# A change to a kernel

A Trainium2 kernel in raw Bass. Each change is traced through the code before it is run; then its result is given, and at the end why.

## The inputs

From the reference program:

~~~python
D_MODEL = 1024
BATCH = 1
SEQ = 512
DEPTH = 1
DEC_BATCH = 8
DEC_SEQ = 4
PAST_LEN = 2048
PAGE_SIZE = 128
HEAD_DIM = 64
N_Q_HEADS = 16
N_KV_HEADS = 2
GQA_GROUP = N_Q_HEADS // N_KV_HEADS
WINDOW = 128
ROPE_THETA = 10000.0
POOL_WIDTH = D_MODEL
POOL_WINDOWS = (2, 4, 8, 16)
N_POOL_GROUPS = len(POOL_WINDOWS)
POOL_GROUP_WIDTH = POOL_WIDTH // N_POOL_GROUPS
POOL_STATE_LEN = max(POOL_WINDOWS) - 1
N_EXPERT_GROUPS = 4
EXPERTS_PER_GROUP = 8
N_EXPERTS = N_EXPERT_GROUPS * EXPERTS_PER_GROUP
TOP_K_INNER = 2
D_EXPERT = 512
MOE_BLOCK = 128
RMS_EPS = 1e-6
Q_W = N_Q_HEADS * HEAD_DIM
KV_W = N_KV_HEADS * HEAD_DIM
OFF_K = Q_W
OFF_V = OFF_K + KV_W
OFF_U = OFF_V + KV_W
OFF_GA = OFF_U + POOL_WIDTH
OFF_GP = OFF_GA + D_MODEL
IN_W = OFF_GP + D_MODEL
kernel_name = 'hybrid_swa_sink_pool_hmoe_step'
_drawn_inputs = setup_inputs
def setup_inputs(seed: int = 0) -> dict:
    key = jax.random.key(seed)
    ks = jax.random.split(key, 24)
    L = DEPTH
    C = POOL_GROUP_WIDTH
    nrm = lambda k, shape, scale: jax.random.normal(k, shape, jnp.float32) * scale
    return {
        'x_prompt': nrm(ks[0], (BATCH, SEQ, D_MODEL), 1.0),
        'x_sample': nrm(ks[1], (DEC_BATCH, DEC_SEQ, D_MODEL), 1.0),
        'cache_k': nrm(ks[2], (L, DEC_BATCH, WINDOW, N_KV_HEADS, HEAD_DIM), 1.0),
        'cache_v': nrm(ks[3], (L, DEC_BATCH, WINDOW, N_KV_HEADS, HEAD_DIM), 1.0),
        'state_pool': nrm(ks[4], (L, DEC_BATCH, POOL_STATE_LEN, POOL_WIDTH), 1.0),
        'norm_mix_g': 1.0 + nrm(ks[5], (L, D_MODEL), 0.05),
        'w_in': nrm(ks[6], (L, D_MODEL, IN_W), D_MODEL ** -0.5),
        'q_norm_g': 1.0 + nrm(ks[7], (L, HEAD_DIM), 0.05),
        'k_norm_g': 1.0 + nrm(ks[8], (L, HEAD_DIM), 0.05),
        'attn_sinks': nrm(ks[9], (L, N_Q_HEADS), 1.0),
        'w_attn_branch': nrm(ks[10], (L, Q_W, D_MODEL), Q_W ** -0.5),
        'pool_mix_w': nrm(ks[11], (L, N_POOL_GROUPS, C, C), C ** -0.5),
        'pool_scale': 1.0 + nrm(ks[12], (L, POOL_WIDTH), 0.1),
        'w_pool_branch': nrm(ks[13], (L, POOL_WIDTH, D_MODEL), POOL_WIDTH ** -0.5),
        'w_out': nrm(ks[14], (L, D_MODEL, D_MODEL), D_MODEL ** -0.5),
        'norm_ffn_g': 1.0 + nrm(ks[15], (L, D_MODEL), 0.05),
        'w_route_group': nrm(ks[16], (L, D_MODEL, N_EXPERT_GROUPS), D_MODEL ** -0.5),
        'b_route_group': nrm(ks[17], (L, N_EXPERT_GROUPS), 0.01),
        'w_route_expert': nrm(ks[18], (L, D_MODEL, N_EXPERTS), D_MODEL ** -0.5),
        'b_route_expert': nrm(ks[19], (L, N_EXPERTS), 0.01),
        'w_expert_gate': nrm(ks[20], (L, N_EXPERTS, D_MODEL, D_EXPERT), D_MODEL ** -0.5),
        'w_expert_up': nrm(ks[21], (L, N_EXPERTS, D_MODEL, D_EXPERT), D_MODEL ** -0.5),
        'w_expert_down': nrm(ks[22], (L, N_EXPERTS, D_EXPERT, D_MODEL), D_EXPERT ** -0.5),
    }
def setup_inputs(seed=0):
    import zlib
    import numpy as np
    out = dict(_drawn_inputs(seed))
    spreads = {}
    factors = {'q_norm_g': 3.873, 'attn_sinks': 4.606, 'b_route_group': 6.363, 'b_route_expert': 5.149}
    for name, (base, spread) in spreads.items():
        noise = np.random.default_rng([zlib.crc32(name.encode()), seed]).standard_normal(out[name].shape)
        drawn = base * np.exp(spread * noise) if base else spread * noise
        out[name] = __import__('jax').numpy.asarray(drawn.astype(out[name].dtype))
    for name, factor in factors.items():
        out[name] = (out[name] * factor).astype(out[name].dtype)
    return out
~~~

## The kernel

This version passes the check below. Parts that the changes do not touch are left out, as marked.

~~~python
from contextlib import ExitStack
import numpy as np
import concourse.bass as bass
from concourse import mybir
ALU = mybir.AluOpType
ACT = mybir.ActivationFunctionType
AX_X = mybir.AxisListType.X
F32 = mybir.dt.float32
BF16 = mybir.dt.bfloat16
U32 = mybir.dt.uint32
I32 = mybir.dt.int32
P = 128
D = 1024
KD = D // P
SEQ = 512
DEC_B, DEC_S = 8, 4
DEC = DEC_B * DEC_S
T = SEQ + DEC
NT = 5
ROWS = [P, P, P, P, DEC]
# ... lines 21 to 23 left out
NKV, NI = 2, 8
# ... lines 25 to 31 left out
NE = NG * EG
DE = 512
JX, JH = D // P, DE // P
C = 64
ROWS_SORTED = 2 * T
NOV = (ROWS_SORTED - 1) // C
# ... lines 38 to 43 stand in the diff
ORDER = [4, 0, 1, 2, 3]
UP = 16
USEG = UP + DEC_S
UW = UP + SEQ + DEC_B * USEG
CONST = {}
_at = 0
for _name, _n in (("ident", 128), ("cos", NT * 32), ("sin", NT * 32), ("dec_mask", 4 * 160),
# ... lines 51 to 56 left out
def constants():
# ... lines 58 to 63 left out
    for row in range(P):
        bb, s = row // 64, row % DEC_S
# ... lines 66 to 93 left out
def above(eng, sem, value):
    if isinstance(value, int) and value <= 0:
        return
    eng.wait_ge(sem, value)
def build(nc, a, o):
    with ExitStack() as ctx:
        def sb(name, shape, dt=F32):
            return ctx.enter_context(nc.sbuf_tensor(name, shape, dt))
        def sem(name):
            return ctx.enter_context(nc.semaphore(name))
# ... lines 104 to 114 left out
        r_bias = sb("r_bias", [P, NG + NE])
        stat = sb("stat", [P, 3, NT])
# ... lines 117 to 123 stand in the diff
                return v
            names = "abcd"[:len(shape)]
            return v.rearrange(f"p ({' '.join(names)}) -> p {' '.join(names)}", **dict(zip(names, shape)))
        def area(at, *shape):
            n = int(np.prod(shape))
            assert at + n <= ARENA
            return split(arena[:, at:at + n], shape)
        hT = area(0, KD, T)
        kT = area(48768, T)
        win_sum = [area(49312 + s * UW, UW) for s in range(2)]
        hU = area(7616, KD, T)
        mixedT = area(7616, KD, T)
        pooledT = area(15232, KD, T)
        gp = merged = pooledT
        qT = area(19584, KD, T)
        attnT = qT
        uT = area(27200, KD, UW)
# ... lines 141 to 160 left out
        ones_f = area(14400, P)
# ... lines 162 to 172 left out
        x_dec = const[:, CONST["cos"][0]:CONST["cos"][0] + D]
        SPLITS = 44160
        split_rows = split(area(SPLITS, 3 * 3 * D // 2).bitcast(BF16), (3, 3, D))
        split_dec = area(SPLITS + 3 * 3 * D // 2, D // 2).bitcast(BF16)
        last_rows = area(49280, D)
# ... lines 178 to 183 left out
        dec_x2T = area(51328, KD, DEC)
        SCRATCH, SCRATCH_END = 52352, 52608
# ... lines 186 to 191 stand in the diff
        y_rows = [area(50304, D)[64 * s:64 * s + C, :] for s in range(2)]
        xT = [area(13888 + s * 512, JX, C) for s in range(2)]
# ... lines 194 to 208 left out
        list_i = sb("list_i", [C, NE], U32)
# ... lines 210 to 214 left out
        ps = ctx.enter_context(nc.psum_tensor("ps", [P, 8, 512], F32))
# ... lines 216 to 221 stand in the diff
        g_in = sem("g_in")
# ... lines 223 to 229 stand in the diff
        kv_rest = sem("kv_rest")
# ... lines 231 to 248 left out
        c11_taken = sem("c11_taken")
# ... lines 250 to 254 left out
        c22_taken = sem("c22_taken")
# ... lines 256 to 262 stand in the diff
        dve_own = sem("dve_own")
        ssq_ready = sem("ssq_ready")
# ... lines 265 to 309 left out
        dec_written = sem("dec_written")
        half_moved = [sem(f"half_moved{b}") for b in range(4)]
        last_written = sem("last_written")
        item_ready = sem("item_ready")
        chunk_in = [sem(f"chunk_in{s}") for s in range(N_CHUNK)]
        last_up = [sem(f"last_up{j}") for j in range(JX // 2)]
# ... lines 316 to 318 left out
        lower_ready = sem("lower_ready")
# ... lines 320 to 325 stand in the diff
        ga_used = sem("ga_used")
# ... lines 327 to 345 left out
        def kind(n):
# ... lines 347 to 389 left out
        def take_probsT(eng, copy, k):
            eng.wait_ge(pT_ready, k + 1)
            above(eng, o_ready, turns[k][0])
            copy(probsT[k % 4], ps[:, 4 - 4 * (k % 2), :]).then_inc(pT_taken[k % 2], 1)
# ... lines 394 to 415 left out
        LAST = 2 * NT - 2
        def x_half(h):
            return last_rows[:, h // LAST * 512:(h // LAST + 1) * 512] if h % 4 == 0 else x_halves[(h - 1) % 4]
        def half_cols(v, h):
            j, c = half_of(h)
            t = ORDER[j]
            return v[t * P:(t + 1) * P, c * 512:(c + 1) * 512]
        SPLIT_HALVES = [h for h in range(LAST) if h == 0 or h % 4]
        def high_words(v):
            return v.bitcast(BF16).rearrange("p (n two) -> p two n", two=2)[:, 1, :]
        def split_parts(h):
            j, c = half_of(h)
            if h == 0:
                own = slice(0, DEC)
                return [(x_dec[own, cols], rest[DEC * n:DEC * (n + 1), :], split_dec[own, cols], split_dec[DEC:2 * DEC, cols],
# ... lines 431 to 436 stand in the diff
        def up_no(e, h):
# ... lines 438 to 443 left out
        def w_up(n):
            return area(CHUNK_AT[n % N_CHUNK], JX // 2, 2, DE)
        def w_down(n):
            return area(CHUNK_AT[n % N_CHUNK], JH, D)
        PIECES = 4
# ... lines 449 to 452 left out
        def piece(n, q):
            rows = area(CHUNK_AT[n % N_CHUNK], PIECES, 4096 // PIECES)[:, q]
            part, e = chunk_of[n]
            if part < 2:
                return rows, a["w_gu"][expert_at(e), part][:, q].rearrange("p u n -> p (u n)")
# ... lines 458 to 466 stand in the diff
            def k_major(v):
# ... lines 468 to 484 left out
            sp.dma_start(x_first[3], a["x"][3 * P:SEQ, :]).then_inc(x_in[3], 16)
            for q in range(4):
                sp.dma_start(x_first[4][DEC * q:DEC * (q + 1), :], a["x"][SEQ:, :]).then_inc(x_in[4], 16)
# ... lines 488 to 500 left out
            sp.dma_start(uT[:, :, UP + SEQ:], a["state_T"]).then_inc(state_in, 16)
# ... lines 502 to 524 left out
            sp.dma_start(x_dec[0:DEC, :], a["x"][SEQ:, :]).then_inc(x_dec_in, 16)
            for h in range(1, 5):
                sp.dma_start(x_half(h), half_cols(a["x"], h)).then_inc(half_in[h - 1], 16)
            sp.dma_start(x_half(LAST), half_cols(a["x"], LAST)).then_inc(last_half_in, 16)
            def load_chunk(n):
                part, e = chunk_of[n]
                if part < 2:
                    sp.dma_start(w_up(n), a["w_gu"][expert_at(e), part]).then_inc(chunk_in[n % N_CHUNK], 16)
# ... lines 533 to 538 left out
            sp.wait_ge(out_ready, half_no(NT - 1, 0) + 1)
            load_chunk(EARLY)
# ... lines 541 to 546 stand in the diff
                part, e = chunk_of[n - N_CHUNK]
                if in_pieces(n):
                    for q in range(PIECES):
                        if q < PIECES - 1:
                            sp.wait_ge(first_pieces, part * (PIECES - 1) + q + 1)
                        else:
                            sp.wait_ge((ga_used, gu_ready)[part], 1)
                        rows, source = piece(n, q)
                        sp.dma_start(rows, source).then_inc(chunk_in[n % N_CHUNK], 16)
                    continue
                sp.wait_ge((ga_used, gu_ready, dn_ready)[part], e + 1)
                if n == up_no(NE - 1, 1):
                    for j in range(JX // 2):
# ... lines 560 to 568 left out
            with sp.If(n_item > 0):
                with sp.Fori(0, n_item) as i:
                    expert = sp.value_load(item_i[0:1, bass.ds(i, 1)], min_val=0, max_val=NE - 1)
                    for h in range(2):
                        sp.dma_start(w_up(h), a["w_gu"][bass.ds(expert, 1), h].squeeze(0)).then_inc(chunk_in[h], 16)
                    sp.dma_start(w_down(2), a["w_ed"][bass.ds(expert, 1)].squeeze(0)).then_inc(chunk_in[2], 16)
# ... lines 575 to 577 left out
                sp.wait_ge(y_out[s], 16 * (NE // 2))
        @block.gpsimd
# ... lines 580 to 591 stand in the diff
            pool.dma_start(o["us"], a["state"][:, DEC_S:, :]).then_inc(nu_out, 16)
            pool.wait_ge(rot_ready, NT)
# ... lines 594 to 596 left out
            pool.dma_start(o["ks"][:, WIN - DEC_S:, :], k_rows[0:DEC, 4, :]).then_inc(kv_out, 16)
            pool.dma_start(o["vs"][:, WIN - DEC_S:, :], v_rows[0:DEC, 4, :]).then_inc(kv_out, 16)
            pool.wait_ge(ssq_ready, NT)
            pool.memset(uT[:, :, 0:UP], 0.0).then_inc(zeros_set, 1)
            pool.wait_ge(c12_act, 4)
# ... lines 602 to 617 stand in the diff
                    pool.wait_ge(rest_ready, h)
                    pool.dma_start(x_half(h + 3), half_cols(a["x"], h + 3)).then_inc(half_moved[h - 2], 16)
            def add_y(index, s):
                pool.indirect_dma_start(
# ... lines 622 to 633 stand in the diff
                add_y(list_i[:, e:e + 1], e % 2)
            pool.wait_ge(item_ready, 1)
# ... lines 636 to 648 left out
        def _(act):
            def copy(out, in_):
                return act.activation(out, in_, ACT.Copy)
            act.wait_ge(zeros_set, 1)
# ... lines 653 to 660 left out
            for n in range(3 * NT):
                u, t = n // NT, tile_of[n]
                r, s, bank = ROWS[t], n % 2, 4 + n % 4
# ... lines 664 to 668 left out
                above(act, rot_ready, n - 1)
                parts = 1 if t < NT - 1 else 2 if u == 0 else 4
                m = w // parts
                for q in range(parts):
                    ins = act.activation(z_sq[s][0:r, q * m:(q + 1) * m], ps[q * r:(q + 1) * r, bank, 0:m], ACT.Square,
                                         scale=stat[q * r:(q + 1) * r, 2, t:t + 1])
                ins.then_inc(z_sq_ready, 1)
# ... lines 676 to 682 stand in the diff
                                       scale=stat[rows, 2, t:t + 1])
                for q in range(parts):
                    ins = act.activation(z_raw[s][0:r, q * m:(q + 1) * m], ps[q * r:(q + 1) * r, bank, 0:m], ACT.Copy,
# ... lines 686 to 690 left out
            def keep_p1(n):
                act.wait_ge(prod_ready, done[(n, "1")])
                above(act, c21_taken, min(n - 1, 12))
                above(act, unit_merged, n - 1 - 12)
                copy(kept[n % 2][0], ps[:, banks(n)[0], 0:HALF]).then_inc(p1_kept, 1)
            def keep_u2(n):
                act.wait_ge(prod_ready, done[(n, "6")])
                copy(kept[n % 2][1], ps[:, banks(n)[0], 0:HALF]).then_inc(u2_kept, 1)
            def keep_u4(n):
# ... lines 700 to 702 left out
                copy(kept[n % 2][0], ps[:, banks(n)[0], 0:HALF]).then_inc(u4_kept, 1)
            def take_c12(n):
                m, bank = tiles_of(n)[0], banks(n)[0]
                act.wait_ge(prod_ready, done[(n, "3")])
                if kind(n) == U:
# ... lines 708 to 710 left out
                    copy(split(uT[:, m, UP + SEQ:], (DEC_B, USEG))[:, :, UP:],
                         split(ps[:, bank, SEQ - HALF:HALF], (DEC_B, DEC_S))).then_inc(c12_act, 1)
# ... lines 713 to 720 left out
                copy(out, ps[:, bank, 0:HALF]).then_inc(c12_act, 1)
# ... lines 722 to 744 left out
            def take_heads(i):
                act.wait_ge(o_ready, i + 1)
                if i == DECODE:
                    out = attnT[:, :, SEQ:].rearrange("p i (b s) -> p b i s", s=DEC_S)
                    copy(out, split(ps[:, 5, 0:256], (DEC_B, NI, DEC_S))).then_inc(o_taken, 1)
                    return
                b, g = group(i)[0:2]
                copy(attnT[:, 4 * g:4 * g + 4, b * P:(b + 1) * P], split(ps[:, 5, :], (4, P))).then_inc(o_taken, 1)
# ... lines 753 to 800 left out
            def gate_a(m):
                act.wait_ge(c12_act, 8)
                act.wait_ge(c21_taken, 8)
                act.activation(uT[:, m, 0:T], uT[:, m, 0:T], ACT.Sigmoid).then_inc(sig_ga, 1)
# ... lines 805 to 839 left out
            def take_turned(h):
                act.wait_ge(turned, h + 1)
                above(act, logit_ready, h - 1)
                if h == 0:
                    copy(dec_x2T, split(ps[:, 4, 0:KD * DEC], (KD, DEC))).then_inc(x2T_taken, 1)
                    return
                copy(x2T[(h - 1) % 2], split(ps[:, 4, :], (4, P))).then_inc(x2T_taken, 1)
# ... lines 847 to 870 left out
            def take_hidT(e, s):
                act.wait_ge(hidT_ready, e + 1)
                copy(hidT[s], split(ps[:, 4, s * JH * C:(s + 1) * JH * C], (JH, C))).then_inc(hidT_taken, 1)
            def do_silu(e, s, scale):
                act.wait_ge(gu_ready, e + 1)
                if isinstance(e, int) and e == 0:
# ... lines 877 to 880 left out
            def take_y(e, s, turn):
                act.wait_ge(dn_ready, e + 1)
# ... lines 883 to 898 stand in the diff
                s = e % 2
                take_hidT(e - 1, 1 - s)
                if e == NE - 1:
# ... lines 902 to 908 stand in the diff
            act.wait_ge(item_ready, 1)
            n_item = act.value_load(n_item_i[0:1, 0:1], min_val=0, max_val=NOV)
# ... lines 911 to 917 stand in the diff
        @block.vector
        def _(dve):
            own = [0]
            def link(ins):
                own[0] += 1
                ins.then_inc(dve_own, 1)
                dve.wait_ge(dve_own, own[0])
# ... lines 925 to 964 left out
                dve.tensor_copy(before_bf, cc("before"))
# ... lines 966 to 1055 left out
            def take_c11(n):
# ... lines 1057 to 1060 left out
                if kind(n) == U:
                    tt(uT[:, m, UP:UP + HALF], y, p1, ALU.add).then_inc(c11_taken, 1)
                elif kind(n) == GA:
                    dve.wait_ge(nu_out, 16 * 3)
                    dve.wait_ge(pooled_ready, m + 2)
                    tt(uT[:, m, 0:HALF], y, p1, ALU.add).then_inc(c11_taken, 1)
# ... lines 1067 to 1081 left out
            def take_c22(n):
# ... lines 1083 to 1086 left out
                if kind(n) == U:
# ... lines 1088 to 1090 left out
                    tt(split(uT[:, m, UP + SEQ:], (DEC_B, USEG))[:, :, UP:], split(xx[:, SEQ - HALF:], (DEC_B, DEC_S)),
                       split(y[:, SEQ - HALF:], (DEC_B, DEC_S)), ALU.add).then_inc(c22_taken, 1)
                elif kind(n) == GA:
                    tt(uT[:, m, HALF:T], xx, y, ALU.add).then_inc(c22_taken, 1)
# ... lines 1095 to 1100 left out
            def take_c12(n):
                m, bank, p1 = tiles_of(n)[0], banks(n)[0], kept[n % 2][0]
# ... lines 1103 to 1109 left out
                tt(p1, uT[:, m, HALF:T], value, ALU.mult).then_inc(c12_dve, 1)
                dve.wait_ge(c12_dve, n - 11)
                tt(merged[:, m, HALF:], gp[:, m, HALF:], p1, ALU.add)
            def take_c21(n):
# ... lines 1114 to 1117 left out
                if kind(n) == U:
                    tt(uT[:, m, UP:UP + HALF], y, u2, ALU.add).then_inc(c21_taken, 1)
                elif kind(n) == GA:
                    tt(uT[:, m, 0:HALF], y, u2, ALU.add).then_inc(c21_taken, 1)
# ... lines 1122 to 1127 left out
            def pool_block(m):
# ... lines 1129 to 1148 left out
                tt(out[:, 0:16], out[:, 0:16], u[:, UP:UP + 16], ALU.subtract).then_inc(pooled_ready, 1)
# ... lines 1150 to 1167 left out
            def normalise(i, v):
# ... lines 1169 to 1175 left out
                s, w, cols = (i + 1) % 2, group(i)[2], slice(4 * v, 4 * v + 4)
# ... lines 1177 to 1187 left out
            dve.wait_ge(z_ready, 3 * NT)
            dve.wait_ge(rotT_taken, NT)
            dve.tensor_copy(kcT[:, :, P:], kT[:, SEQ:].unsqueeze(1).to_broadcast((P, DEC_B, DEC))).then_inc(own_keys, 1)
            dve.wait_ge(state_in, 16)
            dve.wait_ge(zeros_set, 5)
            def take_mixes(*ms):
                for m in ms:
                    dve.wait_ge(mix_ready, 2 * m + 2)
                    ts(mixedT[:, m, HALF:], ps[:, 7, 0:HALF], p_scale[:, m:m + 1], None, ALU.mult).then_inc(mix_taken[1], 1)
            for i in range(N_GROUP):
# ... lines 1198 to 1201 left out
                if n is None:
# ... lines 1203 to 1208 left out
                if n is None:
# ... lines 1210 to 1253 left out
            def add_out(j, c):
# ... lines 1255 to 1257 left out
                if h == 0:
                    dve.wait_ge(x_dec_in, 16)
                    for q, cols in enumerate(slice(at, at + D // 4) for at in range(0, D, D // 4)):
                        ins = tt(x_dec[0:r, cols], ps[DEC * q:DEC * (q + 1), 0, 0:D // 4], x_dec[0:r, cols], ALU.add)
                else:
                    if h < 5:
                        dve.wait_ge(half_in[h - 1], 16)
# ... lines 1265 to 1271 stand in the diff
                k = SPLIT_HALVES.index(h)
                dve.wait_ge(x2_ready, h + 1)
                above(dve, parts_taken, k)
# ... lines 1275 to 1281 left out
            def half_mean(j):
# ... lines 1283 to 1285 left out
                ts(half_ms[0:r, t:t + 1], ssq[0:r, 0, t:t + 1], 1.0 / D, EPS, ALU.mult, ALU.add).then_inc(half_ms_ready, 1)
# ... lines 1287 to 1332 left out
            def first_hots(j):
                out = hot[:, :, j, :] if j < NT - 1 else hot_last
                tt(out, across(cc("place"), 2), over(mark[:, j, 0:2], C), ALU.is_equal).then_inc(hot_ready, 1)
            def one_hots(s, marks):
# ... lines 1337 to 1344 stand in the diff
                r = ROWS[t]
# ... lines 1346 to 1349 left out
                if j == 0:
                    for n in range(1, 3):
                        ins = dve.tensor_copy(mark[n * DEC:(n + 1) * DEC, 0, :], mark[0:DEC, 0, :])
# ... lines 1353 to 1401 left out
            def take_x(e, s):
                dve.wait_ge(xe_ready, e + 1)
                tt(xT[s], split(ps[:, x_bank(s), :], (JX, C)), over(g_ffn[:], C), ALU.mult).then_inc(xe_taken, 1)
# ... lines 1405 to 1408 left out
            def take_y(e, s, turn):
                dve.wait_ge(dn_ready, e + 1)
                above(dve, y_out[s], 16 * turn)
                dve.sem_inc(passed, 1)
                dve.tensor_copy(y_rows[s][0:C, 0:512], ps[0:C, 6 + s, :]).then_inc(y_taken[0], 1)
            def column(table, e):
# ... lines 1415 to 1422 stand in the diff
                if not last:
                    take_x(e + 1, 1 - s)
                if not last and (not isinstance(e, int) or e > 0):
# ... lines 1426 to 1445 left out
            def last_items():
# ... lines 1447 to 1461 left out
                link(tt(item[:, 1, :], item[:, 1, :], steps, ALU.mult))
# ... lines 1463 to 1469 stand in the diff
            dve.wait_ge(gexp_ready, 1)
# ... lines 1471 to 1476 left out
            link(tt(w_second, w_first, e_exp, ALU.mult))
# ... lines 1478 to 1485 stand in the diff
            dve.wait_ge(weights_listed, 1)
# ... lines 1487 to 1491 left out
            base_written(dve)
# ... lines 1493 to 1542 left out
        def _(pe):
            mm, transpose = pe.matmul, pe.transpose
            def rotT(n):
# ... lines 1546 to 1551 left out
                if u == 0:
                    transpose(ps[:, n % 2, 0:r], k_rows[0:r, t, :], ident[0:r, 0:r]).then_inc(rotT_ready, 1)
# ... lines 1554 to 1563 left out
            for n in range(3 * NT):
                u, t = n // NT, tile_of[n]
                r, w, bank = ROWS[t], (256 if u == 0 else 512), 4 + n % 4
# ... lines 1567 to 1572 left out
                above(pe, z_taken, n - 3)
                if t == NT - 1:
                    ins = quarters_product(bank, hU, slot(u, KD, w), w // 4)
                else:
                    for k in range(KD):
# ... lines 1578 to 1580 left out
                        ins = mm(ps[0:r, bank, 0:w], hU[:, k, t * P:t * P + r], slot(u, KD, w)[:, k, :],
# ... lines 1582 to 1584 left out
                    rotT(n - 2)
                if n % NT == NT - 1:
# ... lines 1587 to 1593 stand in the diff
                        ins = mm(ps[:, 2 + j // 4, (j % 4) * P:(j % 4) * P + m], ones_f[0:m, :], r_diag[0:m, j * P:j * P + m],
                                 start=True, stop=True)
# ... lines 1596 to 1598 left out
            def product(n, q):
                (x_bank, y_bank), e, last = banks(n), entry(n), before_it(n)
                left, right = FACTORS[q]
                if q == "1":
# ... lines 1603 to 1612 left out
                    elif kind(last) < POOL:
                        pe.wait_ge(c12_act, last + 1)
                    else:
                        pe.wait_ge(c12_dve, last - 11)
                    if n == 16:
                        pe.wait_ge(o_taken, N_GROUP)
                elif q == "2":
                    if n == 0:
                        pe.wait_ge(z_taken, 3 * NT)
                    elif last is not None:
                        pe.wait_ge(c21_taken, last + 1)
                elif q == "6":
                    pe.wait_ge(p1_kept, n + 1)
                    pe.wait_ge(sums_ready, 4 * n + 4)
                    pe.wait_ge(tsum_ready, (4, 4, 4, 8, 12)[kind(n)])
# ... lines 1628 to 1656 left out
            def scores(i):
# ... lines 1658 to 1660 left out
                if i == DECODE:
                    pe.wait_ge(cache_in, 32)
                    pe.wait_ge(own_keys, 1)
                    for v in range(NKV):
                        rows = slice(64 * v, 64 * v + 64)
# ... lines 1666 to 1673 left out
                for j in range(4):
                    for v in range(NKV):
                        rows = slice(64 * v, 64 * v + 64)
# ... lines 1677 to 1679 left out
            def probsT_turn(k):
# ... lines 1681 to 1686 left out
                for j in range(4):
                    if i == DECODE:
                        rows = d_probs[:, 2 * kb + j // 2, (j % 2) * P:(j % 2 + 1) * P]
                    else:
                        rows = split(probs[(i + 1) % 2][:, 0:8 * w], (NKV, 4, w))[:, v, j, kb * P:(kb + 1) * P]
                    ins = transpose(ps[:, 4 - 4 * (k % 2), j * P:(j + 1) * P], rows, ident)
                ins.then_inc(pT_ready, 1)
            def mixed_values(i):
                above(pe, o_taken, i)
                if i == DECODE:
                    for g in range(4):
# ... lines 1698 to 1700 left out
                        for v in range(NKV):
                            rows = slice(64 * v, 64 * v + 64)
# ... lines 1703 to 1711 left out
                for kb in range(len(tiles)):
                    for v in range(NKV):
                        k, rows = first_turn[i] + v * len(tiles) + kb, slice(64 * v, 64 * v + 64)
# ... lines 1715 to 1783 left out
            def turn(h):
# ... lines 1785 to 1793 left out
            def route(h):
# ... lines 1795 to 1807 left out
                for k in ks:
                    rows = dec_x2T[:, k, :] if h == 0 else x2T[(h - 1) % 2][:, k % 4, :]
# ... lines 1810 to 1846 left out
            def select(s, js, bank=0):
                for j in js:
                    t = ORDER[j]
                    for j, n in SELECT[j]:
                        r = 3 * DEC if j == 0 else P
                        rows = split_dec if j == 0 else split_rows[:, t, n, :] if j < NT - 1 else last_rows
                        places = hot[:, s, j, :] if j < NT - 1 else hot_last[:, s, :]
                        for c in range(2):
# ... lines 1855 to 1863 stand in the diff
            route(2 * NT - 2)
            tile_list(NT - 2)
            pe.wait_ge(hot_ready, NT - 1)
            pe.wait_ge(parts_taken, len(SPLIT_HALVES))
            pe.wait_ge(lower_ready, len(SPLIT_HALVES))
            pe.wait_ge(ssq2_ready, LAST + 1)
# ... lines 1870 to 1872 left out
            pe.wait_ge(hot_ready, NT)
            select(0, (NT - 1,)).then_inc(picked, 1)
# ... lines 1875 to 1881 left out
                ins.then_inc(list_ready, 1)
# ... lines 1883 to 1894 stand in the diff
                    pieces = h == 1 and isinstance(e, int) and e == NE - 1
# ... lines 1896 to 1898 left out
                    for jj in range(JX // 2):
                        if pieces:
                            pe.wait_ge(last_up[jj], 16)
                        j = h * (JX // 2) + jj
                        mm(ps[0:C, 2 + s, :], xT[s][:, j, :], w[:, jj, 1, :], start=j == 0, stop=j == JX - 1)
                        ins = mm(ps[64:64 + C, 2 + s, :], xT[s][:, j, :], w[:, jj, 0, :], start=j == 0, stop=j == JX - 1)
                        if isinstance(e, int) and e == 0 and jj < PIECES - 1:
                            ins.then_inc(first_pieces, 1)
                    ins.then_inc(used, 1)
            def turn_hid(e, s):
                before_transposing(hid_ready, e + 1)
                rows, own = split(hid, (JH, P)), slice(0, C)
                for j in range(JH):
                    ins = transpose(ps[:, 4, (s * JH + j) * C:(s * JH + j + 1) * C], rows[:, j, :], ident[own, own])
                ins.then_inc(hidT_ready, 1)
            def down(e, s, n, more, between=None):
                pieces = isinstance(e, int) and e == NE - 1
# ... lines 1916 to 1918 left out
                for q in range(2):
# ... lines 1920 to 1943 stand in the diff
            ins.then_inc(count_ready, 1)
            down(0, 0, down_no(0), 0, 2)
            for e in range(2, NE):
                s = e % 2
                turn_hid(e - 1, 1 - s)
                if e == NE - 1:
# ... lines 1950 to 1956 stand in the diff
            filled = -(-3 * NE // N_CHUNK)
# ... lines 1958 to 1960 left out
            with pe.If(n_item > 0):
# ... lines 1962 to 1969 stand in the diff
def kernel(x_prompt, x_sample, cache_k, cache_v, state_pool, norm_mix_g, w_in, q_norm_g, k_norm_g, attn_sinks,
# ... lines 1971 to 1976 left out
    by_column = [w_cols[:, :, U_OFF:GA_OFF], w_cols[:, :, GA_OFF:GP_OFF], w_cols[:, :, GP_OFF:],
                 f(w_pool_branch)[0].reshape(KD, P, D).transpose(1, 0, 2),
                 f(w_attn_branch)[0].reshape(NKV, NI, HD, D).transpose(0, 2, 1, 3).reshape(P, KD, D)]
    arrays = {
        "x": np.concatenate([f(x_prompt).reshape(SEQ, D), f(x_sample).reshape(DEC, D)]),
        "cache_k": f(cache_k).reshape(DEC_B, WIN, P), "cache_v": f(cache_v).reshape(DEC_B, WIN, P),
        "cache_kT": f(cache_k).reshape(DEC_B, WIN, P).transpose(2, 0, 1),
        "state": f(state_pool).reshape(DEC_B, PAST_U, D),
        "state_T": np.pad(f(state_pool).reshape(DEC_B, PAST_U, KD, P).transpose(3, 2, 0, 1),
# ... lines 1986 to 1998 left out
        "w_gu": np.stack([f(w_expert_up)[0].reshape(NE, 2, JX // 2, P, DE), f(w_expert_gate)[0].reshape(NE, 2, JX // 2, P, DE)],
                         axis=4).transpose(0, 1, 3, 2, 4, 5),
# ... lines 2001 to 2022 left out
~~~

## The check

Each version is built for the chip and then run in the instruction-level simulator with its race detector on. The run must end, and the outputs must be finite and agree with the reference within bounds. A version can fail by a data race, a semaphore race, a deadlock, NaN or inf, wrong values, a read of memory that it has not written, or a refusal by the build. The simulator fills memory that was never written with NaN and refuses most reads of bytes that still belong to an earlier tile. The race detector takes semaphore waits and drains, with what follows from them, as order. Queue order serves between TensorE's matmuls and transposes, except in the row-tile case below; on another engine it does not order a compute instruction's write after an earlier compute instruction's read, whatever the distance. It also counts as data races, when nothing orders them, two engines on one PSUM bank and 32-partition quadrant, reads included; two matmuls from different row tiles of one tiling mode into one bank and quadrant; and two Pool instructions in which different Q7 cores both read or both write the same 16 partitions, the cores being counted from each operand's start partition. A wait on an engine's compute instruction covers its earlier compute instructions. Most reads of SBUF or PSUM bytes last written under another tensor's name are refused, padding included.

## Change 1, to the kernel above

~~~diff
--- before.py
+++ after.py
@@ -38,6 +38,7 @@
 NOBODY = 1024
 N_CHUNK = 10
 BIAS = 4096
+GATHERED = range(2, 9)
 UNROLL = 10
 MASKED = -1.0e30
 NEVER = -3.0e38
@@ -117,7 +118,7 @@
         z_stat = sb("z_stat", [P, 2, 3, 8])
         a_stat = sb("a_stat", [P, 2, 4, 8])
         d_stat = sb("d_stat", [P, 4, 4])
-        ARENA = 53152
+        ARENA = 54016
         arena = sb("arena", [P, ARENA])
         def split(v, shape):
             if len(shape) == 1:
@@ -186,6 +187,7 @@
         hot = split(area(52608, 2 * (NT - 1) * C // 2).bitcast(BF16), (2, NT - 1, C))
         hot_last = area(52864, 2, C)
         mark_tmp = area(52992, NT, NE)
+        x_rows = [area(52992, D)[64 * s:64 * s + C, :] for s in range(2)]
         CHUNK_AT = [8192] + [19584 + 4096 * c for c in range(6)] + [0, 4096, 15488]
         EARLY = 7
         x_picked = [area(51328 + 512 * s, 512) for s in range(2)]
@@ -216,6 +218,7 @@
         def cc(name, *shape):
             at, n = CONST[name]
             return split(const[:, at:at + n], shape or (n,))
+        x2_rows = nc.dram_tensor("x2_rows", (T, D), F32, kind="Internal").ap()
         ident = cc("ident")
         before_bf, ones_bf = (cbf[:, n * P:(n + 1) * P] for n in range(2))
         ident_in = sem("ident_in")
@@ -223,7 +226,6 @@
         xT_in = [sem(f"xT_in{t}") for t in range(NT)]
         xT_rest = sem("xT_rest")
         hT_first = sem("hT_first")
-        ones_set = sem("ones_set")
         rstd_ready = sem("rstd_ready")
         diag_ready = sem("diag_ready")
         rb_ready = sem("rb_ready")
@@ -256,7 +258,6 @@
         unit_merged = sem("unit_merged")
         sig_ga = sem("sig_ga")
         sig_gp = sem("sig_gp")
-        u_dec_copied = sem("u_dec_copied")
         w_used = sem("w_used")
         zeros_set = sem("zeros_set")
         act_own = sem("act_own")
@@ -320,6 +321,7 @@
         hot_ready = sem("hot_ready")
         picked = sem("picked")
         x_staged = sem("x_staged")
+        x_full = [sem(f"x_full{s}") for s in range(2)]
         item_own = sem("item_own")
         xe_ready = sem("xe_ready")
         xe_taken = sem("xe_taken")
@@ -431,6 +433,10 @@
                          split_dec[2 * DEC:3 * DEC, cols]) for n, cols in enumerate((slice(0, 512), slice(512, D)))]
             upper, middle, lower = (split_rows[:, ORDER[j], n, c * 512:(c + 1) * 512] for n in range(3))
             return [(x_half(h), rest, upper, middle, lower)]
+        SELECTED = [e for e in range(NE) if e not in GATHERED]
+        N_SELECTED = len(SELECTED)
+        def turn_of(e):
+            return SELECTED.index(e) if isinstance(e, int) else e - len(GATHERED)
         SELECT = [[(0, 0)]] + [[(j, n) for n in range(3)] for j in range(1, NT - 1)] + [[(NT - 1, 0)]]
         def x_bank(s):
             return (1, 5)[s]
@@ -458,9 +464,9 @@
             return rows, a["w_ed"][expert_at(e)][:, q]
         def base_written(eng):
             for b in range(4):
-                eng.wait_ge(half_moved[b], 48 if b < 3 else 16)
-            eng.wait_ge(last_written, 16)
-            eng.wait_ge(dec_written, 16)
+                eng.wait_ge(half_moved[b], 80 if b < 3 else 32)
+            eng.wait_ge(last_written, 32)
+            eng.wait_ge(dec_written, 32)
         block = ctx.enter_context(nc.Block())
         @block.sync
         def _(sp):
@@ -541,6 +547,7 @@
             sp.wait_ge(out_ready, LAST + 1)
             load_chunk(EARLY + 1)
             sp.wait_ge(x2_ready, LAST + 1)
+            sp.dma_start(half_cols(x2_rows, LAST), x_half(LAST)).then_inc(last_written, 16)
             sp.dma_start(half_cols(o["y"], LAST), x_half(LAST)).then_inc(last_written, 16)
             load_chunk(N_CHUNK - 1)
             for n in range(N_CHUNK, 3 * NE):
@@ -580,12 +587,11 @@
         def _(pool):
             pool.memset(eps[:], EPS).then_inc(zeros_set, 1)
             pool.wait_ge(zeros_set, 1)
-            pool.memset(ones_f, 1.0).then_inc(ones_set, 1)
-            pool.wait_ge(ones_set, 1)
+            pool.memset(ones_f, 1.0).then_inc(zeros_set, 1)
             for q in range(1, 4):
-                pool.wait_ge(zeros_set, q)
+                pool.wait_ge(zeros_set, q + 1)
                 pool.memset(v_rows[32 * q:32 * q + 32, 4, :], 0.0).then_inc(zeros_set, 1)
-            pool.wait_ge(zeros_set, 4)
+            pool.wait_ge(zeros_set, 5)
             pool.wait_ge(z_ready, NT)
             pool.dma_start(o["ks"][:, 0:WIN - DEC_S, :], a["cache_k"][:, DEC_S:, :]).then_inc(kv_out, 16)
             pool.dma_start(o["vs"][:, 0:WIN - DEC_S, :], a["cache_v"][:, DEC_S:, :]).then_inc(kv_out, 16)
@@ -602,16 +608,18 @@
             pool.wait_ge(c21_taken, 4)
             pool.dma_start(o["up_T"], uT[:, :, UP + SEQ - UP:UP + SEQ]).then_inc(nu_out, 16)
             pool.tensor_copy(split(u_decT.rearrange("p k n -> p (k n)"), (KD, DEC_B, DEC_S)),
-                             uT[:, :, UP + SEQ:].rearrange("p k (b u) -> p k b u", b=DEC_B)[:, :, :, UP:]).then_inc(u_dec_copied, 1)
-            pool.wait_ge(u_dec_copied, 1)
+                             uT[:, :, UP + SEQ:].rearrange("p k (b u) -> p k b u", b=DEC_B)[:, :, :, UP:]).then_inc(zeros_set, 1)
+            pool.wait_ge(zeros_set, 7)
             pool.dma_start(o["us_T"], u_decT).then_inc(nu_out, 16)
             pool.wait_ge(x2_ready, 1)
+            pool.dma_start(x2_rows[SEQ:, :], x_dec[0:DEC, :]).then_inc(dec_written, 16)
             pool.dma_start(o["y"][SEQ:, :], x_dec[0:DEC, :]).then_inc(dec_written, 16)
             for h in range(1, LAST):
                 pool.wait_ge(x2_ready, h + 1)
+                pool.dma_start(half_cols(x2_rows, h), x_half(h)).then_inc(half_moved[(h - 1) % 4], 16)
                 pool.dma_start(half_cols(o["y"], h), x_half(h)).then_inc(half_moved[(h - 1) % 4], 16)
                 if 1 < h < 5:
-                    pool.wait_ge(half_moved[h - 2], 16)
+                    pool.wait_ge(half_moved[h - 2], 32)
                     pool.wait_ge(turned, h)
                     pool.wait_ge(ssq2_ready, h)
                     pool.wait_ge(parts_taken, h)
@@ -622,12 +630,19 @@
                     out=o["y"], out_offset=bass.IndirectOffsetOnAxis(ap=index, axis=0),
                     in_=y_rows[s][0:C, :], in_offset=None, compute_op=ALU.add,
                     bounds_check=T - 1, oob_is_err=False).then_inc(y_out[s], 16)
-            pool.wait_ge(dec_written, 16)
-            for bb in range(4):
-                pool.wait_ge(half_moved[bb], 48 if bb < 3 else 16)
-            pool.wait_ge(last_written, 16)
+            def gather_x(e):
+                pool.indirect_dma_start(
+                    out=x_rows[e % 2][0:C, :], out_offset=None, in_=x2_rows,
+                    in_offset=bass.IndirectOffsetOnAxis(ap=list_i[:, e:e + 1], axis=0),
+                    bounds_check=T - 1, oob_is_err=False).then_inc(x_full[e % 2], 16)
+            base_written(pool)
             pool.wait_ge(rows_listed, 1)
+            for e in GATHERED[0:2]:
+                gather_x(e)
             for e in range(NE):
+                if e + 4 in GATHERED[2:]:
+                    pool.wait_ge(xe_ready, e + 3)
+                    gather_x(e + 4)
                 for q in range(2):
                     pool.wait_ge(y_taken[q], e + 1)
                 above(pool, y_out[(e + 1) % 2], 16 * ((e + 1) // 2))
@@ -676,7 +691,7 @@
                 if u == 0 and t < NT - 1:
                     act.activation(v_rows[:, t, :], ps[:, bank, P:2 * P], ACT.Copy, scale=stat[:, 2, t:t + 1])
                 elif u == 0:
-                    act.wait_ge(zeros_set, 4)
+                    act.wait_ge(zeros_set, 5)
                     for v in range(NKV):
                         rows = slice(64 + 32 * v, 96 + 32 * v)
                         act.activation(v_rows[0:r, t, HD * v:HD * (v + 1)], ps[rows, bank, 0:HD], ACT.Copy,
@@ -883,16 +898,20 @@
                 above(act, y_out[s], 16 * turn)
                 act.sem_inc(passed, 1)
                 copy(y_rows[s][0:C, 512:1024], ps[64:64 + C, 6 + s, :]).then_inc(y_taken[1], 1)
-            def stage_x(e, s, bank=0):
-                act.wait_ge(picked, e + 1)
-                above(act, xe_ready, e - 1)
-                copy(x_picked[s], ps[:, bank, :]).then_inc(x_staged, 1)
+            def stage_x(turn, free, bank=0, s=None):
+                act.wait_ge(picked, turn + 1)
+                above(act, xe_ready, free)
+                copy(x_picked[turn % 2 if s is None else s], ps[:, bank, :]).then_inc(x_staged, 1)
+            def stage(e):
+                turn = SELECTED.index(e)
+                stage_x(turn, SELECTED[turn - 2] + 1)
             stage_x(0, 0)
-            stage_x(1, 1, 3)
+            stage_x(1, 0, 3)
             do_silu(0, 0, root_of(0))
             take_hidT(0, 0)
             do_silu(1, 1, root_of(1))
-            stage_x(2, 0)
+            if 2 in SELECTED:
+                stage(2)
             base_written(act)
             take_y(0, 0, 0)
             for e in range(2, NE):
@@ -902,7 +921,8 @@
                     take_y(e - 1, 1 - s, (e - 1) // 2)
                 do_silu(e, s, root_of(e))
                 if e + 1 < NE:
-                    stage_x(e + 1, 1 - s)
+                    if e + 1 in SELECTED:
+                        stage(e + 1)
                     take_y(e - 1, 1 - s, (e - 1) // 2)
             take_hidT(NE - 1, 1)
             take_y(NE - 1, 1, NE // 2 - 1)
@@ -911,7 +931,7 @@
             with act.If(n_item > 0):
                 with act.Fori(0, n_item) as i:
                     act.wait_ge(rows_listed, i + 2)
-                    stage_x(i + NE, 0)
+                    stage_x(i + N_SELECTED, i + NE, s=0)
                     do_silu(i + NE, 0, item_list_w[0:C, 1:2])
                     take_hidT(i + NE, 0)
                     take_y(i + NE, 0, i + NE // 2)
@@ -1265,7 +1285,7 @@
                     elif h == LAST:
                         dve.wait_ge(last_half_in, 16)
                     else:
-                        dve.wait_ge(half_moved[(h - 1) % 4], 32)
+                        dve.wait_ge(half_moved[(h - 1) % 4], 48)
                     ins = tt(x_half(h), ps[:, out_bank(h), :], x_half(h), ALU.add)
                 ins.then_inc(x2_ready, 1)
             def split_half(h):
@@ -1337,8 +1357,8 @@
                 tt(hot[:, s], across(cc("place"), NT - 1), marks[:, 0:NT - 1].to_broadcast((P, NT - 1, C)), ALU.is_equal)
                 tt(hot_last[:, s:s + 1, :], across(cc("place"), 1), marks[:, NT - 1:].to_broadcast((P, 1, C)), ALU.is_equal)\
                     .then_inc(hot_ready, 1)
-            def hot_places(e, s):
-                dve.wait_ge(picked, e - 1)
+            def hot_places(e, turn, s):
+                dve.wait_ge(picked, turn - 1)
                 one_hots(s, mark[:, :, e:e + 1] if isinstance(e, int) else mark[:, :, bass.ds(e, 1)])
             def hits(j):
                 t = ORDER[j]
@@ -1415,8 +1435,8 @@
                 return table[0:C, 0, e:e + 1] if isinstance(e, int) else table[0:C, 0, bass.ds(e, 1)]
             def step(e, k, half, last=False):
                 s = k % 2
-                if not last and (not isinstance(e, int) or e > 1):
-                    hot_places(e + 1, 1 - s)
+                if not last and (not isinstance(e, int) or e + 1 in SELECTED):
+                    hot_places(e + 1, turn_of(e + 1), (k + 1 - len(GATHERED)) % 2 if not isinstance(e, int) else turn_of(e + 1) % 2)
                 if last:
                     take_y(e - 1, 1 - s, half - (1 - s))
                 hidden(e, s, column(list_w, e))
@@ -1463,7 +1483,7 @@
                 link(dve.tensor_copy(item_i[:], item[:, 0, :]))
                 link(dve.tensor_reduce(total, more, AX_X, ALU.add))
                 dve.tensor_copy(n_item_i[:], total).then_inc(item_ready, 1)
-            dve.wait_ge(half_moved[0], 48)
+            dve.wait_ge(half_moved[0], 80)
             take_x(0, 0)
             dve.wait_ge(list_ready, 1)
             ts(list_i[:], ps[0:C, 5, 0:NE], float(NOBODY), None, ALU.add).then_inc(rows_listed, 1)
@@ -1478,8 +1498,9 @@
             for c, w in enumerate((w_first, w_second)):
                 ins = tt(pick[:, c, :, 1, :], pick[:, c, :, 1, :], over(w, NE), ALU.mult)
             ins.then_inc(hit_ready, 1)
-            hot_places(2, 0)
-            dve.wait_ge(half_moved[1], 48)
+            if 2 in SELECTED:
+                hot_places(2, 2, 0)
+            dve.wait_ge(half_moved[1], 80)
             take_x(1, 1)
             dve.wait_ge(list_ready, 2)
             dve.tensor_copy(list_w[:], split(ps[0:C, 4, 0:2 * NE], (2, NE))).then_inc(weights_listed, 1)
@@ -1587,7 +1608,7 @@
                     pe.wait_ge(z_ready, n + 1)
                     pe.sem_inc(w_used, 1)
                 if n == NT + 1:
-                    pe.wait_ge(ones_set, 1)
+                    pe.wait_ge(zeros_set, 2)
                     pe.wait_ge(diag_ready, 1)
                     for j in range(NT):
                         m = ROWS[j]
@@ -1855,9 +1876,9 @@
                             ins = mm(ps[64 * c:64 * c + C, bank, :], places[0:r], rows[0:r, c * 512:(c + 1) * 512],
                                      start=j == 0, stop=j == NT - 1)
                 return ins
-            def select_rows(e, s):
-                pe.wait_ge(hot_ready, e + NT - 1)
-                pe.wait_ge(x_staged, e)
+            def select_rows(turn, s):
+                pe.wait_ge(hot_ready, turn + NT - 1)
+                pe.wait_ge(x_staged, turn)
                 select(s, range(NT)).then_inc(picked, 1)
             turn(2 * NT - 2)
             tile_ranks(NT - 2)
@@ -1883,12 +1904,22 @@
             def before_transposing(sem, value):
                 pe.wait_ge(sem, value)
                 pe.sem_inc(passed, 1)
-            def turn_x(e, s):
-                before_transposing(x_staged, e + 1)
-                rows = x_picked[s]
+            def turn_x(s, turn, part):
+                before_transposing(x_staged, turn + 1)
                 for j in range(JX // 2):
-                    ins = transpose(split(ps[:, x_bank(s), :], (2, JX // 2, C))[:, :, j, :], rows[:, j * P:(j + 1) * P], ident)
+                    ins = transpose(split(ps[:, x_bank(s), :], (2, JX // 2, C))[:, :, j, :], x_picked[part][:, j * P:(j + 1) * P], ident)
                 ins.then_inc(xe_ready, 1)
+            def turn_gathered(e, s):
+                pe.wait_ge(x_full[s], 16 * ((e - GATHERED[0]) // 2 + 1))
+                rows, own = split(x_rows[s], (JX, P)), slice(64 * s, 64 * s + C)
+                for j in range(JX):
+                    ins = transpose(ps[:, x_bank(s), j * C:(j + 1) * C], rows[:, j, :], ident[own, own])
+                ins.then_inc(xe_ready, 1)
+            def turn_rows(e):
+                if e in GATHERED:
+                    turn_gathered(e, e % 2)
+                else:
+                    turn_x(e % 2, SELECTED.index(e), SELECTED.index(e) % 2)
             def gate_up(e, s, n, more):
                 pe.wait_ge(xe_taken, e + 1)
                 for h, used in enumerate((ga_used, gu_ready)):
@@ -1920,24 +1951,25 @@
                     above(pe, y_taken[q], e - 1)
                 for j in range(JH):
                     if between is not None and j == JH // 2:
-                        turn_x(between, between % 2)
+                        turn_rows(between)
                     if pieces:
                         pe.wait_ge(last_down[j], 16)
                     for q in range(2):
                         ins = mm(ps[64 * q:64 * q + C, 6 + s, :], hidT[s][:, j, :], w_down(n)[:, j, 512 * q:512 * q + 512],
                                  start=j == 0, stop=j == JH - 1)
                 ins.then_inc(dn_ready, 1)
-            turn_x(0, 0)
+            turn_rows(0)
             select(1, (NT - 1,), 3).then_inc(picked, 1)
             tile_list(NT - 1)
             gate_up(0, 0, up_no(0, 0), (0, 0))
             pe.wait_ge(rows_listed, 1)
-            turn_x(1, 1)
+            turn_rows(1)
             pe.wait_ge(hit_ready, NT + 1)
             list_rows(ps[0:C, 4, 0:2 * NE], 1, 2)
             gate_up(1, 1, up_no(1, 0), (0, 0))
             turn_hid(0, 0)
-            select_rows(2, 0)
+            if 2 in SELECTED:
+                select_rows(2, 0)
             for t in range(NT):
                 r = ROWS[t]
                 ins = mm(ps[:, 7, 256:256 + NE], ones_bf[0:r, :], one_hot_bf[0:r, t, :], start=t == 0, stop=t == NT - 1)
@@ -1950,7 +1982,8 @@
                     down(e - 1, 1 - s, down_no(e - 1), 0)
                 gate_up(e, s, up_no(e, 0), (0, 0))
                 if e < NE - 1:
-                    select_rows(e + 1, 1 - s)
+                    if e + 1 in SELECTED:
+                        select_rows(SELECTED.index(e + 1), SELECTED.index(e + 1) % 2)
                     down(e - 1, 1 - s, down_no(e - 1), 0, e + 1)
             turn_hid(NE - 1, 1)
             down(NE - 1, 1, down_no(NE - 1), 0)
@@ -1962,8 +1995,8 @@
                 with pe.Fori(0, n_item) as i:
                     pe.wait_ge(hit_ready, i + (NT + 2))
                     list_rows(ps[0:C, 0, 0:3 * NE], 0, 3)
-                    select_rows(i + NE, 0)
-                    turn_x(i + NE, 0)
+                    select_rows(i + N_SELECTED, 0)
+                    turn_x(0, i + N_SELECTED, 0)
                     gate_up(i + NE, 0, 0, [i * 16 + 16 * (filled + PIECES - 1)] * 2)
                     turn_hid(i + NE, 0)
                     down(i + NE, 0, 2, i * 16 + 16 * filled)
~~~

### Trace

**Step 1. Hunks in order.**
- `GATHERED = range(2, 9)`: experts 2 to 8.
- `ARENA` goes from 53152 to 54016 words.
- `x_rows`: arena columns 52992 to 54015, slot 0 on partitions 0-63 and slot 1 on 64-127.
- `x2_rows`: internal DRAM, (544, 1024).
- Semaphores `ones_set` and `u_dec_copied` removed; `x_full[2]` added.
- `SELECTED`, `N_SELECTED` (25), `turn_of` added; `base_written` now waits for 80/32/32/32.
- SP and Pool also copy x2 into `x2_rows`.
- Pool: the `ones_f` memset and the `u_decT` copy now increment `zeros_set`.
- Pool: `gather_x` added. ACT: v_rows wait 4 to 5, staging counted by turn.
- DVE: half waits 48 and 80, `hot_places` by turn.
- PE: `ones_set` wait becomes `zeros_set` 2; `turn_gathered` and `turn_rows` added, selection by turn.

**Step 2. Space.** `x_rows` ends at 52992 + 1024 = 54016, equal to `ARENA`. The arena takes 216064 bytes per partition. Before it took 212608, and `const` alone holds at least 1152 words beside it, so the builder accepted more than 208 KiB. The other tensors are only partly printed, so no total can be formed. Growth is 3456 bytes. Left open, with little weight.

**Step 3. Half counts.** For b = 0, h = 1 adds 32, the load of half 5 (at h = 2) adds 16, and h = 5 adds 32: 80. b = 1 (2, load 6, 6) and b = 2 (3, load 7, 7) also reach 80. b = 3 has only h = 4: 32. The reload waits for 32, both outgoing copies. DVE waits for 48, the reload included. `last_written` and `dec_written` get two copies each, 32. These counts agree, and `base_written(pool)` orders the `x2_rows` writes before the gathers.

**Step 4. `zeros_set`, counted by hand.** Before: eps memset 1; three v_rows memsets 2, 3, 4; `pool.memset(uT[:, :, 0:UP], 0.0).then_inc(zeros_set, 1)` 5. After: eps 1; `ones_f` 2; v_rows 3, 4, 5; uT memset 6; `u_decT` copy 7. The waiters in turn, Pool's own at its start aside:
- ACT start waits for 1: eps, unchanged.
- PE waits for 2 before reading `ones_f`: correct.
- ACT v_rows wait is 5: correct.
- Pool waits for 7 before the `us_T` DMA: correct.
- DVE has `dve.wait_ge(zeros_set, 5)` after `dve.wait_ge(state_in, 16)`. No hunk touches it.

That last wait used to mean the uT memset. It now means the third v_rows memset.

**Step 5. Does something else order the uT memset before DVE's reads?** The memset writes columns 0 to 15 of each `uT[:, m]`, the zero history in front of the prompt. `pool_block(m)` forms windows of 2 to 16 over `u`, with `win_sum` buffers of full width UW and a correction on `out[:, 0:16]`; those windows need the columns before UP. The body's first lines are left out, but the 16 zero columns and the former wait for the fifth increment have no other printed use on DVE.

Candidate paths from Pool back to DVE:
- `take_c11` for GA waits `nu_out` at 48, which follows the memset on Pool. The next line waits `pooled_ready, m + 2`, so at m = 0 two pool blocks are already done on the same DVE queue. This comes too late.
- `state_in` is an SP load into columns from UP + SEQ on, and says nothing of the memset.
- Pool's wait for `c12_act` at 4 and `c21_taken` at 4 follows the memset and runs in the other direction.
- `ssq_ready` and `rot_ready` are waits by Pool on others.

In the printed lines none closes it. The first pool blocks read uT columns that a Pool memset writes with no order between them. Issue timing may put the memset first, but the detector takes only waits and drains.

**Step 6. Turn numbers.** `SELECTED` = 0, 1, 9, 10, ..., 31. At e = 8, PE runs `select_rows(2, 0)`: it waits `hot_ready` at 6 and `x_staged` at 2. ACT `stage(9)` waits `picked` at 3 and `xe_ready` at `SELECTED[0] + 1` = 1. At e = 31 the turn is 24; `stage(31)` waits `xe_ready` at `SELECTED[22] + 1` = 30. Item 0 uses turn 25, slot 0, with `xe_ready` 32, and in `step` DVE's parity is (k + 1 - 7) % 2 for an `e` that is not an int. With k not fully printed, the parity in `step` cannot be finished here. No cycle appears in the static turns.

**Step 7. Gather slots.** First gathers are for 2 and 3. Then e = 0 waits `xe_ready` at 3 and gathers 4 into slot 0, after expert 2 is transposed; e = 4 waits for 7 and gathers 8. PE waits `x_full[0]` at 16, 32, 48, 64 for experts 2, 4, 6, 8. PE's turn of 2 lies in `down(0, ..., 2)` and waits only on the initial gather, so Pool's wait at e = 0 does not block it. The reuse is ordered. `mark_tmp` shares columns 52992 to 53151; its uses are left out, and the gathers do wait for `rows_listed`.

**Step 8. Are all 64 gathered rows written?** `list_i` is a PSUM sum plus `NOBODY` = 1024, so an empty place holds 1024, above the bound T - 1 = 543, and its row is skipped. 1088 entries over 32 experts average 34, so empty places are expected in experts 2 and 3. Columns from 53152 on did not exist in the old arena and no printed line clears them. `turn_gathered` transposes all 64 rows, 1024 columns each, so it reads never-written NaN bytes. The old selection by one-hot matmul gave zeros there. This is a second fault, of kind G or E, later in the run.

**Step 9. Weighing.** Two independent faults stand. The earlier one is the DVE wait of 5 on `zeros_set`, which after renumbering no longer covers the uT memset; it falls in the pooling phase and the detector would report it on any schedule. The unwritten gathered rows come only in the expert phase. The forecast is that the version fails, first by a data race on `uT[:, :, 0:UP]` between Pool and Vector.

Verdict before the run: it fails with a data race (chance of passing: 4 in 100).

### Result

The version failed with a data race.

~~~text
RaceCondition: Single-core race (core 0)
READ(arena) without proper synchronization with prior op WRITE(arena) which is Pool instruction #17, but this READ is only synchronized with Pool instructions through #9.
Prior Instruction I-426 :  PL Memset wait:S[ssq_ready]>=5 out=[dt.float32@arena_set+27200:[[54016, 128], [688, 8], [1, 16]]] mode=Const constant=0  update:S[zeros_set]++1
Current Instruction I-2297 : DVE TensorTensor wait:S[c11_taken]>=1 out=[dt.float32@arena_set+49313:[[54016, 128], [1, 687]]] in=[dt.float32@arena_set+27201:[[54016, 128], [1, 687]], dt.float32@arena_set+27200:[[54016, 128], [1, 687]]] op=AluOpType.add  update:S[dve_own]++1
~~~

## Trying a fix

Steps 4 and 5 found it. Pool #17, I-426, is the sixth `zeros_set` increment, writing from 27200, `uT`; DVE I-2297 reads 27200 and 27201 into 49313, covered only through Pool #9. DVE must wait for six; the other printed `zeros_set` waits already match.

~~~diff
--- before.py
+++ after.py
@@ -1210,5 +1210,5 @@
             dve.tensor_copy(kcT[:, :, P:], kT[:, SEQ:].unsqueeze(1).to_broadcast((P, DEC_B, DEC))).then_inc(own_keys, 1)
             dve.wait_ge(state_in, 16)
-            dve.wait_ge(zeros_set, 5)
+            dve.wait_ge(zeros_set, 6)
             def take_mixes(*ms):
                 for m in ms:
~~~

Count six is reached only by the `uT` memset, so the DVE reads follow it. The seventh increment waits for `c21_taken` at 4, which DVE likely gives after this wait, so no semaphore race is expected. The main risk is step 8: empty list places leave rows of `x_rows` ungathered, and reading them may be refused. The rest of the change counts consistently, so a pass is more likely. Chance of passing: 72 in 100.

The patched version produced NaN or inf.

~~~text
NonfiniteError: ps has 34816 nan elements, 53.125%
~~~

### A second try, on top of the first

The first fault is gone and a second one, which it hid, shows: step 8's. 34816 elements at 53.125% make an operand of 65536, one `ps` bank of 128 by 512. That is likely `take_x` reading `turn_gathered`'s transposes: 34816 is 128 times 8 times 34, so 34 of 64 places are NaN. An empty place of `list_i` holds `NOBODY`, 1024, above `bounds_check` T - 1 = 543, so `gather_x` brings no row into `x_rows`, yet all 64 are transposed. The gather needs a row for every place, while the scatter must keep 1024 to skip it. A separate index, capped at T - 1, supplies finite rows in every reused slot too. Clearing `x_rows` would need an order against `mark_tmp` and assumes skipped rows keep their bytes.

~~~diff
--- before.py
+++ after.py
@@ -210,4 +210,5 @@
         item_rank = sb("item_rank", [P, 2, NT])
         list_i = sb("list_i", [C, NE], U32)
+        gather_i = sb("gather_i", [C, len(GATHERED)], U32)
         list_w = sb("list_w", [C, 2, NE])
         item_tmp = sb("item_tmp", [C, NE])
@@ -634,5 +635,5 @@
                 pool.indirect_dma_start(
                     out=x_rows[e % 2][0:C, :], out_offset=None, in_=x2_rows,
-                    in_offset=bass.IndirectOffsetOnAxis(ap=list_i[:, e:e + 1], axis=0),
+                    in_offset=bass.IndirectOffsetOnAxis(ap=gather_i[:, e - GATHERED[0]:e - GATHERED[0] + 1], axis=0),
                     bounds_check=T - 1, oob_is_err=False).then_inc(x_full[e % 2], 16)
             base_written(pool)
@@ -1487,4 +1488,5 @@
             take_x(0, 0)
             dve.wait_ge(list_ready, 1)
+            ts(gather_i[:], ps[0:C, 5, GATHERED[0]:GATHERED[-1] + 1], float(NOBODY), float(T - 1), ALU.add, ALU.min)
             ts(list_i[:], ps[0:C, 5, 0:NE], float(NOBODY), None, ALU.add).then_inc(rows_listed, 1)
             dve.wait_ge(gexp_ready, 1)
~~~

Every place now fetches a written row of `x2_rows`; the listed places keep their own index. `rows_listed` follows both DVE instructions, so it covers the new table for Pool and the bank for PE. An empty place likely has weight zero and is still skipped by the scatter, so the repeated row 543 reaches no output. The risks are 28 more bytes per partition in a nearly full memory, and left-out lines on the weights. A pass is likely. Chance of passing: 80 in 100.

The patched version passed the check.

The passing run, not made on a chip, confirms both patches together: the raised wait orders the `uT` memset before Vector's reads, and the capped index lets every transposed row be gathered. It cures both faults and keeps the gathers. It costs a small table and fetches row 543 for empty places. That `take_x` met the NaN is inferred, since the message names no instruction. That empty places carry weight zero, and that the seventh increment comes after Vector's raised wait, rest on left-out lines.

## Why change 1 failed

A wait for a count names no instruction: it passes when that many increments have come, whichever they are. The race message applies this by giving the last Pool instruction that the read is synchronized with. Before the change the fifth increment was the `uT` memset itself. The Trainium skill's overview agrees: engines run independently and meet only through semaphores, so unsynchronised access is a real hazard.

The second rule is that a gather with a bounds check and `oob_is_err=False` brings nothing for an index above the bound, so the rows of its destination that are read need another source. The one-hot matmul, which the gather replaced for experts 2 to 8, wrote every place and gave zeros for the empty ones.

A chip could read stale history columns whenever the memset comes late; timing may hide it (not run). Whether the unwritten gathered rows would reach an output on a chip is not shown, since the scatter skips their places.

The trace in hindsight. The forecast was right. Step 4 decided it by recounting the waiters, and step 5 by finding no other path from the memset to Vector. Step 5 inferred the read of columns 0 to 15 from the window widths, as the body of `pool_block` is left out; the race message settles that. Step 8's second fault was real: once the first was mended, the run ended in NaN. Steps 2, 6 and 7 left the space total, the parity in `step` and `mark_tmp` open. The failing build reached simulation, which settles its space. The patched version passed with the turns and the `mark_tmp` columns as the change left them, so neither made this check fail.

To carry over. When an increment is added to or moved onto a counted semaphore, list the increments in order and recheck every waiter on every engine, those outside the diff included, for the instruction that its number now means. When a gather replaces a product that wrote every place, ask what fills the places that it skips.
